# A change to a kernel

A Trainium2 kernel in Tile. Each change is traced through the code before it is run; then its result is given, and at the end why.

## The inputs

From the reference program:

~~~python
D_MODEL = 1024
BATCH = 1
SEQ = 128
DEPTH = 2
DEC_BATCH = 1
DEC_SEQ = 512
PAST_LEN = 128
GRID_W = 64
N_EVEN = (DEPTH + 1) // 2
N_ODD = DEPTH // 2
MIX_A = D_MODEL // 2
H_B = D_MODEL // 256
DH_B = 64
W_B = H_B * 2 * DH_B
H_C = D_MODEL // 128
DH_C = 64
W_C = H_C * DH_C
H_D = D_MODEL // 128
KV_D = H_D // 4
DH_D = 64
W_D = H_D * DH_D
MIX_WIDTH = MIX_A + W_B
IN_EVEN = 3 * MIX_A + 3 * W_B
IN_ODD = 3 * W_C + W_D + 2 * KV_D * DH_D
D_FF = 4 * D_MODEL
CONV_W = 3
NA_WIN_R = 8
NA_WIN_C = 16
SWA_WINDOW = 128
SWA_BLOCK = 128
Q_BLOCK = 128
DENSE_KEY_LIMIT = 2048
ROPE_BASE = 10000.0
EPS = 1e-6
NEG = -1e30
kernel_name = 'hybrid_diffusion_ctx_prefix_step'
_drawn_inputs = setup_inputs
def setup_inputs(seed: int = 0) -> dict:
    key = jax.random.key(seed)
    ks = iter(jax.random.split(key, 40))
    def nrm(shape, scale):
        return jax.random.normal(next(ks), shape, jnp.float32) * scale
    def gain(shape):
        return 1.0 + nrm(shape, 0.05)
    return {
        'x_prompt': nrm((BATCH, SEQ, D_MODEL), 1.0),
        'x_sample': nrm((DEC_BATCH, DEC_SEQ, D_MODEL), 1.0),
        'cache_diff_k': nrm((DEC_BATCH, N_EVEN, H_B, 2, PAST_LEN, DH_B), 1.0),
        'cache_diff_v': nrm((DEC_BATCH, N_EVEN, H_B, PAST_LEN, 2 * DH_B), 1.0),
        'cache_na_k': nrm((DEC_BATCH, N_ODD, H_C, PAST_LEN, DH_C), 1.0),
        'cache_na_v': nrm((DEC_BATCH, N_ODD, H_C, PAST_LEN, DH_C), 1.0),
        'cache_swa_k': nrm((DEC_BATCH, N_ODD, KV_D, PAST_LEN, DH_D), 1.0),
        'cache_swa_v': nrm((DEC_BATCH, N_ODD, KV_D, PAST_LEN, DH_D), 1.0),
        'c': nrm((DEC_BATCH, D_MODEL), 1.0),
        'c_ctx': nrm((D_MODEL,), 1.0),
        'mod_w': nrm((DEPTH, D_MODEL, 6 * D_MODEL), D_MODEL ** -0.5),
        'mod_b': nrm((DEPTH, 6 * D_MODEL), 0.02),
        'norm_mix_pre': gain((DEPTH, D_MODEL)),
        'norm_mix_post': gain((DEPTH, D_MODEL)),
        'norm_mlp_pre': gain((DEPTH, D_MODEL)),
        'norm_mlp_post': gain((DEPTH, D_MODEL)),
        'w_in_even': nrm((N_EVEN, D_MODEL, IN_EVEN), D_MODEL ** -0.5),
        'conv_w': nrm((N_EVEN, CONV_W, MIX_A), CONV_W ** -0.5),
        'lambda_q1': nrm((N_EVEN, DH_B), 0.1),
        'lambda_k1': nrm((N_EVEN, DH_B), 0.1),
        'lambda_q2': nrm((N_EVEN, DH_B), 0.1),
        'lambda_k2': nrm((N_EVEN, DH_B), 0.1),
        'subln': gain((N_EVEN, 2 * DH_B)),
        'w_in_odd': nrm((N_ODD, D_MODEL, IN_ODD), D_MODEL ** -0.5),
        'rpb': nrm((N_ODD, H_C, 2 * NA_WIN_R - 1, 2 * NA_WIN_C - 1), 0.1),
        'sink': nrm((N_ODD, H_D), 0.5),
        'w_out': nrm((DEPTH, MIX_WIDTH, D_MODEL), MIX_WIDTH ** -0.5),
        'mlp_w1': nrm((DEPTH, D_MODEL, D_FF), D_MODEL ** -0.5),
        'mlp_w2': nrm((DEPTH, D_FF, D_MODEL), D_FF ** -0.5),
    }
def setup_inputs(seed=0):
    import zlib
    import numpy as np
    out = dict(_drawn_inputs(seed))
    spreads = {}
    factors = {'lambda_q2': 8.0, 'lambda_k2': 7.97, 'subln': 18.305, 'rpb': 5.797, 'sink': 8.0}
    for name, (base, spread) in spreads.items():
        noise = np.random.default_rng([zlib.crc32(name.encode()), seed]).standard_normal(out[name].shape)
        drawn = base * np.exp(spread * noise) if base else spread * noise
        out[name] = jnp.asarray(drawn.astype(out[name].dtype))
    for name, factor in factors.items():
        out[name] = (out[name] * factor).astype(out[name].dtype)
    return out
~~~

## The kernel

This version passes the check below. Parts that the changes do not touch are left out, as marked.

~~~python
import math
from contextlib import ExitStack, contextmanager
from itertools import chain
import numpy as np
import concourse.bass as bass
import concourse.tile as tile
from concourse import mybir
from concourse.masks import make_identity
F32 = mybir.dt.float32
F32R = mybir.dt.float32r
AF = mybir.ActivationFunctionType
ALU = mybir.AluOpType
AX = mybir.AxisListType
PSUM = bass.MemoryType.PSUM
DRAM = bass.MemoryType.DRAM
P = 128
D = 1024
KC = 8
T = 640
NT = 5
NS = 4
HD = 64
EPS = 1e-6
# ... lines 24 to 29 stand in the diff
        self.tc, self.nc, self.I, self.O = tc, tc.nc, I, O
        pool = lambda name, **k: ctx.enter_context(tc.tile_pool(name=name, **k))
        self.const = pool("const", bufs=1)
        self.rowp = pool("rowp", bufs=1)
        self.stats = pool("stats", bufs=10)
        self.small = pool("small", bufs=8)
        self.wpool = pool("w", bufs=1)
        self.s10 = pool("s10", bufs=10)
        self.shared = pool("shared", bufs=1)
        self.ps = pool("ps", bufs=1, space=PSUM)
        self.dram = pool("scratch", bufs=1, space=DRAM)
        self.n = self.turn = 0
        self.begun = []
    def nm(self, s):
        self.n += 1
        return f"{s}_{self.n}"
# ... lines 46 to 58 stand in the diff
        sb, ps = self.PHASES[name]
        with self.tc.tile_pool(name=self.nm(name), bufs=1, reuse_waits="tile") as a, \
                self.tc.tile_pool(name=self.nm(name + "ps"), bufs=1, space=PSUM, reuse_waits="tile") as b:
            old = getattr(self, "cur", None)
            self.cur = (sb, ps, a, b)
            self.wide = name in ("first", "wide")
            yield
            self.cur = old
    def tk(self, name, w=1024, dt=F32, tag=None):
        sb, _, pool, _ = self.cur
        tag = tag or (name if name in sb else "t2" if w <= 512 else "ln")
        if tag in self.SHARED:
            sb, pool = self.SHARED, self.shared
        return pool.tile([P, w], dt, tag=tag, bufs=sb[tag][1], name=self.nm(name))
    def pp(self, tag):
        _, ps, _, pool = self.cur
        return pool.tile([P, ps[tag][0]], F32, tag=tag, bufs=ps[tag][1], name=self.nm(tag))
    def sm(self, name, w=8):
        return self.small.tile([P, w], F32, tag="sm", name=self.nm(name))
    def mm(self):
        self.turn += 1
        if self.wide and self.turn % 3 == 0:
            return self.po()
        return self.ps.tile([P, 512], F32, tag="mm", bufs=2, name=self.nm("mm"))
    def po(self):
        return self.ps.tile([P, 512], F32, tag="po", bufs=1, name=self.nm("po"))
    def pt(self):
        return self.ps.tile([P, 512], F32, tag="pt", name=self.nm("pt"))
    def constants(self):
        nc, I, c = self.nc, self.I, self.const
        self.ident = c.tile([P, P], F32, name="ident")
        make_identity(nc, self.ident)
        self.ones = c.tile([P, 1], F32, name="ones")
        nc.vector.memset(self.ones, 1.0)
        self.mhalf = c.tile([P, 8], F32, name="mhalf")
        nc.vector.memset(self.mhalf, -0.5)
        vr = self.tk("vr", 128)
        nc.sync.dma_start(vr[:93], I["vecs"])
        mb = self.tk("mb", 128)
        nc.sync.dma_start(mb[:96], I["modb"])
        p = self.pt()
        nc.tensor.transpose(p[:, 0:93], vr[:93, :], self.ident[:93, :93])
        self.cols = c.tile([P, 93], F32, name="cols")
        nc.vector.tensor_copy(self.cols, p[:, 0:93])
        for c0 in (16, 61):
# ... lines 104 to 112 left out
        self.silu = c.tile([P, 8, 2], F32, name="silu")
# ... lines 114 to 116 left out
        self.npre = lambda li, w: self.cols[:, 16 + (2 * li + w) * 8:24 + (2 * li + w) * 8]
        self.npost = lambda li, w: self.cols[:, 61 + (2 * li + w) * 8:69 + (2 * li + w) * 8]
        self.convw = self.cols[:, 48:60]
        self.subl = c.tile([P, 1], F32, name="subl")
        nc.vector.tensor_scalar(self.subl, self.cols[:, 60:61], 1.0 - LAM_INIT, None, ALU.mult)
        self.A = {}
        self.B = {}
        for li in range(2):
            for w in range(2):
                self.A[li, w] = c.tile([P, 2, 8], F32, name=f"A{li}{w}")
                self.B[li, w] = c.tile([P, 2, 8], F32, name=f"B{li}{w}")
# ... lines 128 to 133 left out
        nc, I, c = self.nc, self.I, self.const
# ... lines 135 to 140 left out
        pr = self.tk("pr", 128).rearrange("p (a d) -> p a d", a=2)
# ... lines 142 to 145 left out
        self.neglam = c.tile([P, 1], F32, name="neglam")
# ... lines 147 to 153 left out
        return self.wpool.tile([P, 2, 512], F32, tag="raw", bufs=3, name=self.nm("raw"))
    def unit(self, w, r0, cols, lo):
        nc = self.nc
        hl = self.wpool.tile([P, 2, 2, 512], F32R, tag="hl", bufs=4, name=self.nm("hl"))
        width = sum(n for _, n in cols)
        raw = self.raw()[:, :, :width]
        d = 0
        for c0, n in cols:
            nc.sync.dma_start(raw[:, :, d:d + n], w[r0:r0 + 256, c0:c0 + n].rearrange("(k p) n -> p k n", p=P))
            d += n
        hi = hl[:, 0, :, :width]
        nc.scalar.copy(hi, raw)
        eng = nc.vector if lo == "dve" else nc.gpsimd
        eng.tensor_tensor(hl[:, 1, :, :width], raw, hi.bitcast(F32), ALU.subtract)
        return hl
    def slab(self, w, r0, cols, lo="dve", nu=4):
        return [self.unit(w, r0 + u * 256, cols, lo) for u in range(nu)]
    def gemm_tok(self, units, lhi, llo, out, width=512):
        nc = self.nc
        nk = 2 * len(units)
        for kc in range(nk):
            u = units[kc // 2]
            hi, lo = u[:, 0, kc % 2, :width], u[:, 1, kc % 2, :width]
            nc.tensor.matmul(out, lhi(kc), hi, start=kc == 0, stop=False)
            nc.tensor.matmul(out, lhi(kc), lo, start=False, stop=False)
            nc.tensor.matmul(out, llo(kc), hi, start=False, stop=kc == nk - 1)
    def gemm_feat(self, units, m, rhi, rlo, out):
        nc = self.nc
        for kc in range(KC):
            u = units[kc // 2]
            hi = u[:, 0, kc % 2, m * P:(m + 1) * P]
            lo = u[:, 1, kc % 2, m * P:(m + 1) * P]
            nc.tensor.matmul(out, hi, rhi(kc), start=kc == 0, stop=False)
            nc.tensor.matmul(out, hi, rlo(kc), start=False, stop=False)
            nc.tensor.matmul(out, lo, rhi(kc), start=False, stop=kc == KC - 1)
    def background(self, jobs, n=1):
        for job in self.begun:
            job()
        self.begun = []
        for _ in range(n):
            if jobs:
                with self.tc.high_priority(-300):
                    self.begun.append(jobs.pop(0)())
    def weave(self, main, n_main, fill, n_fill):
        done = 0
        for i in range(n_main):
            while done * n_main < i * n_fill:
                next(fill)
                done += 1
            next(main)
        for _ in main:
# ... lines 205 to 211 stand in the diff
        n = pv.shape[2]
        b = self.modb[:, li * 48 + vec * 8 + k0:][:, :n].unsqueeze(1).to_broadcast([P, 2, n])
        cs = slice(k0, k0 + n)
        t = self.sm("t", 2 * n).rearrange("p (c k) -> p c k", c=2)
        if vec % 3 == 2:
            nc.vector.tensor_tensor(t, pv, b, ALU.add)
            g = self.npost(li, w)[:, cs].unsqueeze(1).to_broadcast([P, 2, n])
            nc.vector.tensor_tensor(t, t, g, ALU.mult)
            nc.tensor.transpose(rows, t.rearrange("p c k -> p (c k)"), self.ident)
            row = self.rowp.tile([8, P], F32, tag="grow", name=self.nm("grow"))
            nc.vector.tensor_copy(row, rows)
            gi = (li * 2 + w) * 2
# ... lines 224 to 235 stand in the diff
            s = self.silu[:, kc, c:c + 1]
            if first:
# ... lines 238 to 259 stand in the diff
        c0 = vec * 1024 + half * 512
        acc = self.tk("acc").rearrange("p (c n) -> p c n", c=2)
        for u in range(4):
            r = self.tk("mraw").rearrange("p (k n) -> p k n", k=2)
            nc.sync.dma_start(r, mw[u * 256:(u + 1) * 256, c0:c0 + 512].rearrange("(k p) n -> p k n", p=P))
            for j in range(2):
                self.mod_acc(acc, r[:, j, :], 2 * u + j, u + j == 0)
        return lambda: self.mod_sum(li, vec, half, acc)
    def mod_sum(self, li, vec, half, acc):
        nc = self.nc
        p = self.mm()
        for k in range(4):
            for c in range(2):
                nc.tensor.matmul(p[:, 2 * k + c:2 * k + c + 1], acc[:, c, k * P:(k + 1) * P], self.ones,
# ... lines 274 to 280 left out
    def new_h(self, name="h"):
        return [[self.slot(name + "hi", F32R) for _ in range(2)], [self.slot(name + "lo", F32R) for _ in range(2)]]
    def square_sum(self, x, ss, junk):
        self.nc.scalar.activation(junk, x, AF.Square, accum_out=ss)
    def normed_T(self, x, junk):
        nc = self.nc
        ss = self.sm("ss", 2)
# ... lines 288 to 298 left out
    def split(self, hi, lo, v, eng=None):
        self.nc.scalar.copy(hi, v)
        (eng or self.nc.vector).tensor_tensor(lo, v, hi.bitcast(F32), ALU.subtract)
    def pre_norm(self, x, t, li, w, H):
        nc = self.nc
        cond = 0 if t < NS else 1
        A, B = self.A[li, w][:, cond, :], self.B[li, w][:, cond, :]
        cs = slice(t * P, (t + 1) * P)
# ... lines 307 to 316 left out
    def load_gates(self, gi):
        G = []
# ... lines 319 to 323 left out
    def x_in(self, stage, t):
        if stage < 0:
            return self.I["x_sample"][t * P:(t + 1) * P, :] if t < NS else self.I["x_prompt"]
        return self.xs[stage][t * P:(t + 1) * P, :]
    def gate_first(self, Y0, t, G):
        ss = self.stats.tile([P, 2], F32, tag="yss", name=self.nm("yss"))
# ... lines 330 to 332 left out
    def post_norm(self, y0, y1, ss, t, stage, G):
# ... lines 334 to 338 left out
        nc.vector.tensor_tensor(yg, y1, G[0 if t < NS else 1][:, 512:], ALU.mult)
        r = self.rstd(ss)
        for n, y in enumerate((y0, yg)):
            c = slice(n * 512, (n + 1) * 512)
            nc.vector.scalar_tensor_tensor(x[:, c], y, r, x[:, c], ALU.mult, ALU.add)
        if stage < 3:
            nc.sync.dma_start(self.xs[stage][t * P:(t + 1) * P, :], x)
        else:
            out = self.O["y_sample"][t * P:(t + 1) * P, :] if t < NS else self.O["y_prompt"]
            nc.sync.dma_start(out, x)
        return x
    def new_y(self):
        return [self.s10.tile([P, 5, 512], F32, tag="s10", name=self.nm("yacc")) for _ in range(2)]
    def mlp(self, li, H, jobs, after):
        nc, I = self.nc, self.I
        Y = self.new_y()
        rhs = lambda part, c0, n: (lambda kc: H[part][kc // 4][:, kc % 4, c0:c0 + n])
        for b in range(4):
            F = self.new_h("f")
            for s in range(2):
                units = self.slab(I["mlp_w1"][li], 0, ((b * 1024 + s * 512, 512),), lo="dve" if b else "pool")
                for c0, n in GROUPS:
                    for m in range(4):
                        p = self.mm()
                        self.gemm_feat(units, m, rhs(0, c0, n), rhs(1, c0, n), p[:, :n])
                        q = self.tk("r", 384, tag="t3")[:, :n]
                        nc.scalar.activation(q, p[:, :n], AF.Relu)
                        hi = F[0][s][:, m, c0:c0 + n]
                        nc.scalar.activation(hi, q, AF.Square)
                        nc.vector.tensor_tensor(q, q, q, ALU.mult)
                        nc.vector.tensor_tensor(F[1][s][:, m, c0:c0 + n], q, hi.bitcast(F32), ALU.subtract)
                if b:
                    self.background(jobs)
            for n in range(2):
                units = self.slab(I["mlp_w2"][li], b * 1024, ((n * 512, 512),))
                for t in range(NT):
# ... lines 375 to 383 left out
                if b == 3 and n == 0:
                    G = self.load_gates(li * 2 + 1)
                    ss = [self.gate_first(Y[0], t, G) for t in range(NT)]
# ... lines 387 to 390 left out
    def w_out(self, li, n, gs, y, sink, lo="dve"):
        units = []
        for g in gs:
            units += self.slab(self.I["w_out"][li], g * 512, ((n * 512, 512),), lo=lo, nu=2)
        for t in range(NT):
            at = lambda part: (lambda kc: y[gs[kc // 4] * 4 + kc % 4][part][:, t * P:(t + 1) * P])
            p = self.mm()
            self.gemm_tok(units, at(0), at(1), p)
            sink(p, t)
            yield
    def w_out_part(self, li, gs, y, Y, first):
        nc = self.nc
        def sink(p, t):
            if first:
                nc.scalar.copy(Y[:, t, :], p)
            else:
                nc.vector.tensor_tensor(Y[:, t, :], Y[:, t, :], p, ALU.add)
        return self.w_out(li, 0, gs, y, sink)
    def new_y0(self):
        return self.s10.tile([P, 5, 512], F32, tag="s10", name=self.nm("yacc"))
    def rope(self, p, t, nh, out):
        nc = self.nc
        w = nh * 64
        a = self.tk("ra", w)
        b = self.tk("rb", w)
        cb = self.cos[:, t, :].unsqueeze(1).to_broadcast([P, nh, 64])
        nc.vector.tensor_tensor(a.rearrange("p (h d) -> p h d", d=64), p.rearrange("p (h d) -> p h d", d=64), cb, ALU.mult)
        v5 = lambda ap, s: ap.rearrange("p (h x s q) -> p h x s q", x=2, s=2, q=16)[:, :, :, s, :]
        sv = self.sin[:, t, :].rearrange("p (x s q) -> p x s q", x=2, s=2)
        for s in range(2):
            sb = sv[:, :, s, :].unsqueeze(1).to_broadcast([P, nh, 2, 16])
            nc.vector.tensor_tensor(v5(b, s), v5(p, 1 - s), sb, ALU.mult)
        nc.gpsimd.tensor_tensor(out, a, b, ALU.add)
    def transpose4(self, src, n=4, p=None):
        p = self.pt() if p is None else p
# ... lines 426 to 505 stand in the diff
        nc, w = self.nc, self.I["w_in_even"]
        u = self.slot("u", c=644)
        for b in (0, 513, 514, 643):
            nc.gpsimd.memset(u[:, :, b:b + 1], 0.0)
        rhs = lambda part, c0, n: (lambda kc: H[part][kc // 4][:, kc % 4, c0:c0 + n])
        for which in (2, 1, 0):
            units = self.slab(w, 0, ((which * 512, 512),), lo="pool")
            self.background(jobs)
            for m in range(4):
                if which == 0:
                    cb = self.tk("cb", 642)
                    nc.vector.tensor_scalar(cb, u[:, m, 0:642], self.convw[:, m:m + 1], None, ALU.mult)
                    for k in (1, 2):
                        nc.vector.scalar_tensor_tensor(cb, u[:, m, k:k + 642], self.convw[:, 4 * k + m:4 * k + m + 1],
                                                       cb, ALU.mult, ALU.add)
                for c0, n in GROUPS:
                    p = self.mm()
                    self.gemm_feat(units, m, rhs(0, c0, n), rhs(1, c0, n), p[:, :n])
                    parts = ((0, 256, 0),) if c0 == 0 else ((256, 256, 0), (512, 128, 2))
                    for s0, ln, off in parts:
                        pv = p[:, s0 - c0:s0 - c0 + ln]
                        uv = u[:, m, 1 + s0 + off:1 + s0 + off + ln]
                        if which == 2:
                            nc.scalar.copy(uv, pv)
                        elif which == 1:
                            nc.vector.tensor_tensor(uv, pv, uv, ALU.mult)
                        else:
                            nc.vector.tensor_tensor(u[:, m, s0:s0 + ln], pv, cb[:, s0 + off:s0 + off + ln], ALU.mult)
                    if which or m < 3 or c0 == 0:
                        yield
        yA = [self.slot("yA", F32R) for _ in range(2)]
        for m in range(4):
            self.split(yA[0][:, m, :], yA[1][:, m, :], u[:, m, 0:T])
# ... lines 539 to 600 stand in the diff
        lhs = lambda part, t: (lambda kc: H[part][kc // 4][:, kc % 4, t * P:(t + 1) * P])
        rhs = lambda part, c0, n: (lambda kc: H[part][kc // 4][:, kc % 4, c0:c0 + n])
        ckT = self.tk("ckT", 512).rearrange("p (k n) -> p k n", n=P)
        ckx = self.tk("ckx", 512, tag="e")
        nc.sync.dma_start(ckx.rearrange("p (h d) -> p h d", d=64), I["cache_na_k"].rearrange("h t d -> t h d"))
        nc.scalar.copy(ckT, self.transpose4(ckx))
        dkv = self.s10.tile([P, 2304], F32, tag="s10", name="dkv")
        dkT = dkv[:, 0:1536].rearrange("p (g n) -> p g n", g=2)
        dkx = self.tk("dkx", 256, tag="e")
        for c in range(2):
            nc.sync.dma_start(dkx.rearrange("p (g c d) -> p g c d", c=2, d=64)[:, :, c, :],
                              I["cache_swa_k"].rearrange("g t d -> t g d"))
        nc.scalar.copy(dkT[:, :, T:], self.transpose4(dkx, 2))
        dv = dkv[:, 1536:].rearrange("p (k n) -> p k n", n=P)
        self.swam = self.tk("swam", 640, tag="mask")
        nc.sync.dma_start(self.swam, I["swa_mask"])
        nc.sync.dma_start(dv[:, 5, :].rearrange("p (g d) -> p g d", d=64), I["cache_swa_v"].rearrange("g t d -> t g d"))
        units = self.slab(w, 0, ((2048, 256),), lo="pool")
        self.background(jobs)
        for t in range(NT):
# ... lines 621 to 623 left out
            k1 = self.tk("k1", 128)
# ... lines 625 to 636 left out
        def q_tiles():
            units = self.slab(w, 0, ((1536, 512),), lo="pool")
# ... lines 639 to 668 left out
        cv = self.s10.tile([P, 5, 512], F32, tag="s10", name="cv")
        cvs = self.tk("cvs", 2048).rearrange("p (j n) -> p j n", j=4)
        nc.sync.dma_start(cvs[:, 3, :].rearrange("p (h d) -> p h d", d=64), I["cache_na_v"].rearrange("h t d -> t h d"))
        fill = chain(qg, v_tiles())
        for t in range(NT):
            self.weave(self.swa_attn(t, dq, dkT, dv, yD), 8, fill, (2, 2, 2, 1, 1)[t])
        vv = self.vs.rearrange("(r c) f -> c r f", r=8)
# ... lines 676 to 679 left out
        mask = self.tk("mask", 768).rearrange("p (a n) -> p a n", a=3)
        nc.sync.dma_start(mask, I["na_mask"])
        qT, kT = self.slot("cq"), self.slot("ck")
# ... lines 683 to 697 left out
        for _ in qk_groups(0):
# ... lines 699 to 742 left out
        pT = self.tk("pT", nk).rearrange("p (c n) -> p c n", n=P)
# ... lines 744 to 766 left out
    def na_pair(self, hc, qT, kT, ckT, cv, cvs, yC, mask):
        nc = self.nc
        bias = []
# ... lines 770 to 780 left out
        for i in range(2):
            hp = slice(64 * i, 64 * i + 64)
            h = 2 * hc + i
            for j in range(4):
# ... lines 785 to 791 left out
                nx = self.sm("nx", 1)
# ... lines 793 to 804 left out
        pt = self.transpose4(y).rearrange("p j n -> p (j n)").rearrange("p (c r) -> p c r", r=8)
        hi, lo = (a[:, 0:512].rearrange("p (r c) -> p c r", r=8) for a in yC)
        self.split(hi, lo, pt)
    def swa_attn(self, t, dq, dkT, dv, yD):
        nc = self.nc
        cs = slice(t * P, (t + 1) * P)
        o = self.po()
        l, nx8 = self.sm("l"), self.sm("nx8")
        if t == 0:
            segs, m0, nk, chunks = ((0, 0, 256), (256, T, 128)), 256, 384, (0, 1, 5)
        elif t == NS:
            segs, m0, nk, chunks = ((0, 512, 128),), 0, 128, (4,)
        else:
            n = 256 if t == NS - 1 else 384
            segs, m0, nk = ((0, T, 128), (128, (t - 1) * P, n)), 0, n + 128
            chunks = (5,) + tuple(range(t - 1, t - 1 + n // P))
        for h in range(8):
            hp, hc, g = slice(64 * (h % 2), 64 * (h % 2) + 64), h // 2, h // 4
            s = self.pp("s")[:, :nk]
            for d0, k0, n in segs:
                nc.tensor.matmul(s[:, d0:d0 + n], dq[hp, hc, cs], dkT[hp, g, k0:k0 + n], start=True, stop=True)
            e = self.softmax(s, self.swam[:, m0:m0 + nk], nk, self.nsink[:, h:h + 1], nx8[:, h:h + 1], l[:, h:h + 1])
            self.p_times_v(e, nk, [dv[:, c, g * 64:g * 64 + 64] for c in chunks], o[:, h * 64:h * 64 + 64],
                           nc.scalar.copy)
            yield
        nc.vector.tensor_tensor(nx8, nx8, self.sinkb, ALU.add)
        nc.scalar.activation(nx8, nx8, AF.Exp)
        nc.vector.tensor_tensor(l, l, nx8, ALU.add)
        nc.vector.reciprocal(l, l)
        y = self.tk("y", 512)
        nc.vector.tensor_tensor(y.rearrange("p (h d) -> p h d", d=64), o.rearrange("p (h d) -> p h d", d=64),
                                l.unsqueeze(2).to_broadcast([P, 8, 64]), ALU.mult)
        self.split(yD[0][:, :, cs], yD[1][:, :, cs], self.transpose4(y))
# ... lines 838 to 847 stand in the diff
        with self.phase("mix1"):
            y, Y0 = self.mixer1(H, todo)
        with self.phase("wide"):
            self.rest(1, y, Y0, todo, [])
    def rest(self, li, y, Y0, todo, jobs):
        nc = self.nc
        H = self.new_h()
        def after(p, t):
            self.pre_norm(self.post_norm(Y0[:, t, :], p, ss[t], t, li * 2, G), t, li, 1, H)
        for _ in self.w_out_part(li, (1 - li,), y, Y0, False):
            pass
        while todo or self.begun:
            self.background(todo)
        G = self.load_gates(li * 2)
        ss = [self.gate_first(Y0, t, G) for t in range(NT)]
        for _ in self.w_out(li, 1, (0, 1), y, after, lo="pool"):
# ... lines 864 to 877 left out
_OUTS = {
# ... lines 879 to 895 left out
    ql, kl = np.arange(128)[:, None], np.arange(128)[None, :]
# ... lines 897 to 901 left out
    for i, (j, w0) in enumerate(((0, 0), (1, 8), (3, 32))):
# ... lines 903 to 910 left out
    rows = [i["c"], i["c_ctx"]]
    for li in range(2):
        rows += [i["norm_mix_pre"][li], i["norm_mlp_pre"][li]]
    rows += [i["conv_w"][0], i["subln"][0]]
    for li in range(2):
# ... lines 916 to 939 left out
    I = {k: nc.dram_tensor(k, a.shape, mybir.dt.from_np(a.dtype), kind="ExternalInput").ap() for k, a in arrays.items()}
    O = {k: nc.dram_tensor(k, s, F32, kind="ExternalOutput").ap() for k, s in _OUTS.items()}
# ... lines 942 to 946 left out
~~~

## The check

Each version is built for the chip and then run in the instruction-level simulator with its race detector on. The run must end, and the outputs must be finite and agree with the reference within bounds. A version can fail by a data race, a semaphore race, a deadlock, NaN or inf, wrong values, a read of memory that it has not written, or a refusal by the build. The simulator fills memory that was never written with NaN and refuses most reads of bytes that still belong to an earlier tile. Tile gives a tile its slot at its first write; tiles of one tag take their slots in the order in which the code first writes them, while other ready work may be reordered; a deadlock over slots is found when the kernel is built.

## Change 1, to the kernel above

~~~diff
--- before.py
+++ after.py
@@ -24,6 +24,9 @@
 NEG = -1e30
 LAM_INIT = 0.8 - 0.6 * math.exp(-0.3 * 0)
 GROUPS = ((0, 256), (256, 384))
+N_PE = 2
+X0 = 0
+LOOK = 2
 ROOT = 32.0
 class Trunk:
     def __init__(self, ctx, tc, I, O):
@@ -46,13 +49,13 @@
     def slot(self, name, dt=F32, c=640):
         t = self.s10.tile([P, 4, c], dt, tag="s10", name=self.nm(name))
         return t
-    SHARED = {"t2": (512, 4), "ln": (1024, 4)}
+    SHARED = {"t2": (512, 4)}
     PHASES = {
-        "first": ({"x0": (1024, 5), "acc1": (256, 2)}, {"acc": (512, 2), "tp": (512, 2)}),
-        "mix0": ({"ckT": (512, 1), "cv0": (512, 1), "e": (640, 5), "pT": (640, 3), "cb": (642, 1)}, {"big": (1024, 2)}),
-        "mix1": ({"cvs": (2048, 1), "e": (512, 3), "pT": (512, 2), "mask": (768, 1), "win": (384, 1), "bias": (1024, 2), "ckT": (512, 1)},
+        "first": ({"x0": (1024, 1), "acc1": (512, 4), "mw": (2048, 4), "ab": (8, 16)}, {"acc": (512, 2), "tp": (512, 2)}),
+        "mix0": ({"ln": (1024, 3), "ck0": (512, 1), "v0": (768, 2), "e": (640, 4), "pT": (640, 3), "cb": (642, 1)}, {"big": (1024, 2)}),
+        "mix1": ({"ln": (1024, 4), "cvs": (2048, 1), "e": (512, 3), "pT": (512, 2), "mask": (768, 1), "win": (384, 1), "bias": (1024, 2), "ckT": (512, 1)},
                  {"s": (512, 2), "pe": (512, 2)}),
-        "wide": ({"G": (1024, 2), "x": (1024, 3), "t3": (512, 6)}, {"tp": (512, 4)}),
+        "wide": ({"ln": (1024, 4), "G": (1024, 2), "x": (1024, 3), "t3": (512, 6)}, {"tp": (512, 4)}),
     }
     @contextmanager
     def phase(self, name):
@@ -205,7 +208,7 @@
             pass
         for _ in range(n_fill - done):
             next(fill)
-    def mod_dest(self, li, vec, k0, ps, rows=None):
+    def mod_dest(self, li, vec, k0, ps, rows=None, out=None):
         nc = self.nc
         w, is_scale = vec // 3, vec % 3 == 1
         pv = ps.rearrange("p (k c) -> p c k", c=2)
@@ -224,12 +227,15 @@
             for c in range(2):
                 nc.sync.dma_start(self.grow[gi + c, k0 * P:(k0 + 4) * P].rearrange("(k n) -> k n", n=P),
                                     row[4 * c:4 * c + 4, :])
-        elif is_scale:
-            nc.vector.tensor_tensor(t, pv, b, ALU.add)
-            g = self.npre(li, w)[:, cs].unsqueeze(1).to_broadcast([P, 2, n])
-            nc.vector.scalar_tensor_tensor(self.A[li, w][:, :, cs], t, 1.0, g, ALU.add, ALU.mult)
         else:
-            nc.vector.tensor_tensor(self.B[li, w][:, :, cs], pv, b, ALU.add)
+            if out is None:
+                out = (self.A if is_scale else self.B)[li, w][:, :, cs]
+            if is_scale:
+                nc.vector.tensor_tensor(t, pv, b, ALU.add)
+                g = self.npre(li, w)[:, cs].unsqueeze(1).to_broadcast([P, 2, n])
+                nc.vector.scalar_tensor_tensor(out, t, 1.0, g, ALU.add, ALU.mult)
+            else:
+                nc.vector.tensor_tensor(out, pv, b, ALU.add)
     def mod_acc(self, acc, w, kc, first):
         nc = self.nc
         for c in range(2):
@@ -238,22 +244,30 @@
                 nc.vector.tensor_scalar(acc[:, c, :], w, s, None, ALU.mult)
             else:
                 nc.vector.scalar_tensor_tensor(acc[:, c, :], w, s, acc[:, c, :], ALU.mult, ALU.add)
-    def mod_chunk(self, k):
-        nc = self.nc
-        w = [self.tk("mw").rearrange("p (k n) -> p k n", n=P) for _ in range(2)]
-        for i in range(2):
-            c0 = i * 1024 + k * P
-            nc.sync.dma_start(w[i], self.I["mod_w"][0][:, c0:c0 + P].rearrange("(k p) n -> p k n", p=P))
-        p = self.pt()
-        for kc in range(KC):
-            nc.tensor.matmul(p[:, 0:2], w[1][:, kc, :], self.silu[:, kc, :], start=kc == 0, stop=kc == KC - 1)
-        self.mod_dest(0, 1, k, p[:, 0:2])
-        acc = self.tk("acc1", 256).rearrange("p (c n) -> p c n", c=2)
-        for kc in range(KC):
-            self.mod_acc(acc, w[0][:, kc, :], kc, kc == 0)
-        for c in range(2):
-            nc.tensor.matmul(p[:, 2 + c:3 + c], acc[:, c, :], self.ones, start=True, stop=True)
-        self.mod_dest(0, 0, k, p[:, 2:4])
+    def mod_load(self, k):
+        nc = self.nc
+        w = self.tk("mw", 2048).rearrange("p (k v n) -> p k v n", v=2, n=P)
+        for v in (1, 0):
+            c0 = v * 1024 + k * P
+            nc.sync.dma_start(w[:, :, v, :], self.I["mod_w"][0][:, c0:c0 + P].rearrange("(k p) n -> p k n", p=P))
+        return w.rearrange("p k v n -> p k (v n)")
+    def mod_chunk(self, k, w):
+        nc = self.nc
+        p = self.pt() if k % 3 == 2 else self.pp("tp")
+        acc = self.tk("acc1", 512).rearrange("p (c n) -> p c n", c=2)
+        for kc in range(N_PE, KC):
+            self.mod_acc(acc, w[:, kc, :], kc, kc == N_PE)
+        out = []
+        for v in (1, 0):
+            for kc in range(N_PE):
+                nc.tensor.matmul(p[:, 2 * v:2 * v + 2], w[:, kc, v * P:(v + 1) * P], self.silu[:, kc, :],
+                                 start=kc == 0, stop=False)
+            for c in range(2):
+                nc.tensor.matmul(p[:, 2 * v + c:2 * v + c + 1], acc[:, c, v * P:(v + 1) * P], self.ones,
+                                 start=N_PE == 0, stop=True)
+            out.append(self.tk("ab", 2))
+            self.mod_dest(0, v, k, p[:, 2 * v:2 * v + 2], out=out[-1].unsqueeze(2))
+        return out
     def mod_slab(self, li, vec, half):
         nc = self.nc
         mw = self.I["mod_w"][li]
@@ -426,80 +440,110 @@
         for k in range(n):
             self.nc.tensor.transpose(p[:, k * P:(k + 1) * P], src[:, k * P:(k + 1) * P], self.ident)
         return p[:, :n * P].rearrange("p (k n) -> p k n", n=P)
-    def qkv0_evac(self, which, p, t, dst):
-        nc, O = self.nc, self.O
-        if which == 2:
-            nc.scalar.copy(dst[:, t, :], p)
-            if t == NS:
-                nc.sync.dma_start(O["new_diff_v"].rearrange("h t d -> t h d"),
-                                    dst[:, t, :].rearrange("p (h d) -> p h d", d=128))
-            return
-        q = self.tk("qk", 512)
+    def new_head(self, h):
+        nc, I = self.nc, self.I
+        k = self.s10.tile([P, 2304], F32R, tag="s10", name=self.nm("k0"))
+        v = self.tk("v0", 768).rearrange("p (t d) -> p t d", d=P)
+        nc.sync.dma_start(v[:, 5, :], I["cache_diff_v"][h])
+        return dict(h=h, q=self.qS[:, h % 2].rearrange("p (m n) -> p m n", m=2),
+                    kA=k[:, 0:1536].rearrange("p (m n) -> p m n", m=2), kl=k[:, 1536:], v=v, qk={})
+    def stack(self, hd, t0, n, p):
+        nc = self.nc
+        q, kA, kl = hd["q"], hd["kA"], hd["kl"]
+        pq, pk = p[:, 0:n * P], p[:, n * P:(n + 2) * P]
+        cq = slice(t0 * P, (t0 + n) * P)
+        ck = slice(t0 * P, (t0 + 2) * P)
+        for m in range(2):
+            own, other = slice(64 * m, 64 * m + 64), slice(64 - 64 * m, 128 - 64 * m)
+            nc.scalar.mul(q[own, m, cq], pq[own], 0.125)
+            nc.vector.scalar_tensor_tensor(q[other, m, cq], pq[own], 0.125, q[own, m, cq].bitcast(F32),
+                                           ALU.mult, ALU.subtract)
+            nc.scalar.copy(kA[own, m, ck], pk[own])
+            nc.scalar.copy(kA[other, m, ck], pk[own])
+            nc.vector.tensor_tensor(kl[own, ck], pk[own], kA[own, m, ck].bitcast(F32), ALU.subtract)
+    def head_evac(self, hd, t, p):
+        nc, O, h = self.nc, self.O, hd["h"]
+        nc.scalar.copy(hd["v"][:, t, :], p[:, 256:384])
+        qk = self.tk("qk", 256)
+        hd["qk"][t] = qk
         if t < NS:
-            self.rope(p, t, 8, q)
+            self.rope(p[:, 0:256], t, 4, qk)
+            if t % 2 == 0:
+                return
+            a = hd["qk"][t - 1]
+            src = (a[:, 0:P], qk[:, 0:P], a[:, P:], qk[:, P:])
         else:
-            nc.scalar.copy(q, p)
-            if which == 1:
-                nc.sync.dma_start(O["new_diff_k"].rearrange("h m t d -> t (h m) d"),
-                                    q.rearrange("p (a d) -> p a d", d=64))
-        nc.scalar.mul(dst[:, :, t * P:(t + 1) * P], self.transpose4(q), 0.125 if which == 0 else 1.0)
+            nc.vector.tensor_copy(qk, p[:, 0:256])
+            nc.sync.dma_start(O["new_diff_k"][h].rearrange("m t d -> t m d"), qk[:, P:].rearrange("p (m d) -> p m d", d=64))
+            nc.sync.dma_start(O["new_diff_v"][h], hd["v"][:, t, :])
+            src = (qk[:, 0:P], self.ck0[:, h * P:(h + 1) * P], qk[:, P:])
+        pt = self.pt()
+        for i, x in enumerate(src):
+            nc.tensor.transpose(pt[:, i * P:(i + 1) * P], x, self.ident)
+        self.stack(hd, t - t % 2, len(src) - 2, pt)
+    def head_cols(self, h):
+        return tuple((1536 + 512 * i + P * h, P) for i in range(3))
+    def qkv_head(self, H, h, out):
+        units = self.slab(self.I["w_in_even"], 0, self.head_cols(h), lo="pool")
+        lhs = lambda part, t: (lambda kc: H[part][kc // 4][:, kc % 4, t * P:(t + 1) * P])
+        hd = self.new_head(h)
+        out.append(hd)
+        for t in range(NT):
+            p = self.mm()
+            self.gemm_tok(units, lhs(0, t), lhs(1, t), p[:, :384], width=384)
+            self.head_evac(hd, t, p)
+            yield
     def start(self):
         nc = self.nc
         self.constants()
-        H, qT = self.new_h(), self.slot("qT")
+        H = self.new_h()
         xT = [self.slot("xT") for _ in range(2)]
-        xt = [self.tk("x0") for _ in range(NT)]
+        xt = []
+        for _ in range(2):
+            s = self.s10.tile([P, 2, D], F32, tag="s10", name=self.nm("x0"))
+            xt += [s[:, 0, :], s[:, 1, :]]
+        xt.append(self.tk("x0"))
         for t in range(NT):
-            nc.scalar.dma_start(xt[t], self.x_in(-1, t))
+            nc.sync.dma_start(xt[t], self.x_in(-1, t))
+            if t == X0:
+                w0 = self.mod_load(0)
         for t in range(NT):
             cs = slice(t * P, (t + 1) * P)
             p = self.normed_T(xt[t], [self.tk("junk", 512) for _ in range(2)])
             nc.scalar.copy(xT[0][:, :, cs], p[0])
-            nc.vector.tensor_copy(xT[1][:, :, cs], p[1])
+            nc.scalar.copy(xT[1][:, :, cs], p[1])
         ps = [self.mm() if t < 3 else self.pp("acc") for t in range(NT)]
+        ab = [self.mod_chunk(0, w0)]
         for k in range(KC):
-            self.mod_chunk(k)
+            while len(ab) < min(KC, k + LOOK + 1):
+                ab.append(self.mod_chunk(len(ab), self.mod_load(len(ab))))
+            A, B = ab[k]
             hi, lo = (H[i][k // 4][:, k % 4, :] for i in range(2))
             for c, cs in enumerate((slice(0, 512), slice(512, 640))):
                 v = xT[k // 4][:, k % 4, cs]
-                nc.scalar.activation(v, v, AF.Identity, bias=self.B[0, 0][:, c, k:k + 1],
-                                     scale=self.A[0, 0][:, c, k:k + 1])
+                nc.scalar.activation(v, v, AF.Identity, bias=B[:, c:c + 1], scale=A[:, c:c + 1])
             self.split(hi, lo, xT[k // 4][:, k % 4, :], nc.gpsimd)
             if k % 2 == 0:
-                u = self.unit(self.I["w_in_even"], k * P, ((1536, 512),), "pool")
+                u = self.unit(self.I["w_in_even"], k * P, self.head_cols(0), "pool")
             for t in range(NT):
                 cs = slice(t * P, (t + 1) * P)
                 first, last = k == 0, k == KC - 1
-                nc.tensor.matmul(ps[t], hi[:, cs], u[:, 0, k % 2], start=first, stop=False)
-                nc.tensor.matmul(ps[t], hi[:, cs], u[:, 1, k % 2], start=False, stop=False)
-                nc.tensor.matmul(ps[t], lo[:, cs], u[:, 0, k % 2], start=False, stop=last)
+                nc.tensor.matmul(ps[t][:, :384], hi[:, cs], u[:, 0, k % 2, :384], start=first, stop=False)
+                nc.tensor.matmul(ps[t][:, :384], hi[:, cs], u[:, 1, k % 2, :384], start=False, stop=False)
+                nc.tensor.matmul(ps[t][:, :384], lo[:, cs], u[:, 0, k % 2, :384], start=False, stop=last)
         self.late_constants()
-        for t in range(NT):
-            self.qkv0_evac(0, ps[t], t, qT)
-        return H, qT
-    def mixer0(self, H, qT, jobs):
-        nc, I = self.nc, self.I
-        w = I["w_in_even"]
-        lhs = lambda part, t: (lambda kc: H[part][kc // 4][:, kc % 4, t * P:(t + 1) * P])
-        kT, v = self.slot("kT"), self.s10.tile([P, 5, 512], F32, tag="s10", name="v0")
-        ckT = self.tk("ckT", 512).rearrange("p (k n) -> p k n", n=P)
-        cv = self.tk("cv0", 512)
-        ck = self.tk("ck0", 512, tag="e")
-        nc.sync.dma_start(ck.rearrange("p (a d) -> p a d", d=64), I["cache_diff_k"].rearrange("h m t d -> t (h m) d"))
-        nc.sync.dma_start(cv.rearrange("p (a d) -> p a d", d=128), I["cache_diff_v"].rearrange("h t d -> t h d"))
-        nc.scalar.copy(ckT, self.transpose4(ck))
-        for which, dst in ((1, kT), (2, v)):
-            units = self.slab(w, 0, ((1536 + which * 512, 512),), lo="pool")
-            self.background(jobs, which)
-            for t in range(NT):
-                p = self.mm()
-                self.gemm_tok(units, lhs(0, t), lhs(1, t), p)
-                self.qkv0_evac(which, p, t, dst)
+        return H, ps
+    def mixer0(self, H, jobs):
+        nc = self.nc
         yB = [self.slot("yB", F32R) for _ in range(2)]
-        out = []
+        out, heads = [], [self.head0]
         conv = self.conv_branch(H, jobs, out)
-        for t, n in ((4, 3), (0, 7), (1, 7), (2, 6), (3, 6)):
-            self.weave(self.diff_attn(t, qT, kT, ckT, v, cv, yB), 4, conv, n)
+        for h in range(4):
+            fill, n = (chain(self.qkv_head(H, h + 1, heads), conv), 5) if h < 3 else (conv, 0)
+            n += (6, 6, 6, 11)[h]
+            self.weave(self.diff_attn(heads[h], yB), 6, fill, n)
+            if h < 3:
+                self.background(jobs)
         yA, Y0 = out
         return [(y[0][:, k, :], y[1][:, k, :]) for y in (yA, yB) for k in range(4)], Y0
     def conv_branch(self, H, jobs, out):
@@ -539,62 +583,65 @@
         out += [yA, self.new_y0()]
         yield
         yield from self.w_out_part(0, (0,), [(yA[0][:, k, :], yA[1][:, k, :]) for k in range(4)], out[1], True)
-    def diff_attn(self, t, qT, kT, ckT, v, cv, yB):
-        nc = self.nc
-        lat = t < NS
-        nk = 640 if lat else 128
-        cs = slice(t * P, (t + 1) * P)
-        l = self.sm("l").rearrange("p (h m) -> p h m", m=2)
+    def diff_attn(self, hd, yB):
+        nc = self.nc
+        h, q, kA, kl, v = (hd[n] for n in ("h", "q", "kA", "kl", "v"))
+        l = self.sm("l", 10).rearrange("p (m t) -> p m t", m=2)
+        y = self.tk("y0", 640, tag="e")
         o = self.po()
-        for h in range(4):
+        for t in (4, 0, 1, 2, 3):
+            lat = t < NS
+            cs = slice(t * P, (t + 1) * P)
             pr = []
             for m in range(2):
-                q = qT[64 * m:64 * m + 64, h, cs]
+                own = slice(64 * m, 64 * m + 64)
                 s = self.pp("big")
-                if lat:
-                    nc.tensor.matmul(s[:, 0:512], q, kT[64 * m:64 * m + 64, h, 0:512], start=True, stop=True)
-                    nc.tensor.matmul(s[:, 512:640], q, ckT[64 * m:64 * m + 64, h, :], start=True, stop=True)
-                else:
-                    nc.tensor.matmul(s[:, 0:128], q, kT[64 * m:64 * m + 64, h, cs], start=True, stop=True)
+                segs = ((0, 384, 128), (384, 640, 512)) if lat else ((512, 768, 0),)
+                for k0, k1, d in segs:
+                    nc.tensor.matmul(s[:, d:d + k1 - k0], q[:, m, cs], kA[:, m, k0:k1], start=True, stop=False)
+                    nc.tensor.matmul(s[:, d:d + k1 - k0], q[own, m, cs], kl[own, k0:k1], start=False, stop=True)
+                if m == 0:
+                    po = o[:, cs] if lat else s[:, 512:640]
+                s = s[:, 128:768] if lat else s[:, 128:256]
+                nk = 640 if lat else 128
                 nx = self.sm("nx", 1)
-                nc.vector.tensor_reduce(nx, s[:, :nk], AX.X, ALU.max, negate=True)
+                nc.vector.tensor_reduce(nx, s, AX.X, ALU.max, negate=True)
                 e = self.tk("e", nk)
-                nc.scalar.activation(e, s[:, :nk], AF.Exp, bias=nx, accum_out=l[:, h, m:m + 1])
+                nc.scalar.activation(e, s, AF.Exp, bias=nx, accum_out=l[:, m, t:t + 1])
                 pr.append(e)
             rc = self.sm("rc", 1)
-            nc.vector.reciprocal(rc, l[:, h, 1:2])
-            nc.vector.scalar_tensor_tensor(rc, l[:, h, 0:1], self.neglam, rc, ALU.mult, ALU.mult)
+            nc.vector.reciprocal(rc, l[:, 1, t:t + 1])
+            nc.vector.scalar_tensor_tensor(rc, l[:, 0, t:t + 1], self.neglam, rc, ALU.mult, ALU.mult)
             nc.vector.scalar_tensor_tensor(pr[0], pr[1], rc, pr[0], ALU.mult, ALU.add)
             pd = self.tk("pT", nk).rearrange("p (c n) -> p c n", n=P)
-            nchunk = nk // P
-            pt = self.transpose4(pr[0], min(4, nchunk))
-            nc.scalar.copy(pd[:, 0:min(4, nchunk), :], pt)
+            nc.scalar.copy(pd[:, 0:min(4, nk // P), :], self.transpose4(pr[0], min(4, nk // P)))
             if lat:
-                pt = self.transpose4(pr[0][:, 512:640], 1)
-                nc.vector.tensor_copy(pd[:, 4:5, :], pt)
-            for c in range(nchunk):
-                if lat:
-                    vv = v[:, c, h * P:(h + 1) * P] if c < 4 else cv[:, h * P:(h + 1) * P]
-                else:
-                    vv = v[:, t, h * P:(h + 1) * P]
-                nc.tensor.matmul(o[:, h * P:(h + 1) * P], pd[:, c, :], vv, start=c == 0, stop=c == nchunk - 1)
+                nc.vector.tensor_copy(pd[:, 4:5, :], self.transpose4(pr[0][:, 512:640], 1))
+            order = (0, 1, 2, 3, 5) if lat else (4,)
+            for i, c in enumerate(order):
+                nc.tensor.matmul(po, pd[:, i, :], v[:, c, :], start=i == 0, stop=i == len(order) - 1)
+            if not lat:
+                nc.scalar.copy(y[:, 512:640], po)
             yield
-        r0 = self.sm("r0", 4)
-        nc.vector.reciprocal(r0, l[:, :, 0])
-        ss = self.sm("ss", 4)
-        yb = self.tk("yb", 512)
-        for h in range(4):
-            nc.scalar.activation(yb[:, h * P:(h + 1) * P], o[:, h * P:(h + 1) * P], AF.Square, scale=r0[:, h:h + 1],
-                                 accum_out=ss[:, h:h + 1])
+        r0 = self.sm("r0", 5)
+        nc.vector.reciprocal(r0, l[:, 0, :])
+        ss = self.sm("ss", 5)
+        for t in range(NT):
+            src = o[:, t * P:(t + 1) * P] if t < NS else y[:, 512:640]
+            nc.scalar.activation(self.tk("junk", P), src, AF.Square, scale=r0[:, t:t + 1], accum_out=ss[:, t:t + 1])
         nc.gpsimd.tensor_scalar(ss, ss, 1.0 / P, EPS, ALU.mult, ALU.add)
-        nc.gpsimd.tensor_tensor(ss, ss, self.mhalf[:, :4], ALU.pow)
+        nc.gpsimd.tensor_tensor(ss, ss, self.mhalf[:, :5], ALU.pow)
         nc.vector.tensor_tensor(ss, ss, r0, ALU.mult)
-        nc.vector.tensor_tensor(yb.rearrange("p (h d) -> p h d", d=P), o.rearrange("p (h d) -> p h d", d=P),
-                                ss.unsqueeze(2).to_broadcast([P, 4, P]), ALU.mult)
-        p = self.transpose4(yb)
-        nc.scalar.activation(yB[0][:, :, cs], p, AF.Copy, scale=self.subl)
-        nc.vector.scalar_tensor_tensor(yB[1][:, :, cs], p, self.subl, yB[0][:, :, cs].bitcast(F32),
-                                       ALU.mult, ALU.subtract)
+        y3 = y.rearrange("p (t d) -> p t d", d=P)
+        nc.vector.tensor_tensor(y3[:, 0:4, :], o.rearrange("p (t d) -> p t d", d=P),
+                                ss[:, 0:4].unsqueeze(2).to_broadcast([P, 4, P]), ALU.mult)
+        nc.vector.tensor_scalar(y3[:, 4, :], y3[:, 4, :], ss[:, 4:5], None, ALU.mult)
+        for c0, n in ((0, 4), (512, 1)):
+            p = self.transpose4(y[:, c0:], n).rearrange("p k n -> p (k n)")
+            hi, lo = (yB[i][:, h, c0:c0 + n * P] for i in range(2))
+            nc.scalar.activation(hi, p, AF.Copy, scale=self.subl)
+            nc.vector.scalar_tensor_tensor(lo, p, self.subl, hi.bitcast(F32), ALU.mult, ALU.subtract)
+        yield
     def mixer1(self, H, jobs):
         nc, I, O = self.nc, self.I, self.O
         w = I["w_in_odd"]
@@ -838,10 +885,17 @@
     def run(self):
         jobs = lambda li, vecs: [lambda v=v, h=h: self.mod_slab(li, v, h) for v in vecs for h in range(2)]
         with self.phase("first"):
-            H, qT = self.start()
+            H, ps = self.start()
+            self.qS = self.s10.tile([P, 2, 1280], F32R, tag="s10", name="qS")
         todo = jobs(0, (2, 4, 3))
         with self.phase("mix0"):
-            y, Y0 = self.mixer0(H, qT, todo)
+            self.ck0 = self.tk("ck0", 512)
+            self.nc.sync.dma_start(self.ck0.rearrange("p (a d) -> p a d", d=64),
+                                   self.I["cache_diff_k"].rearrange("h m t d -> t (h m) d"))
+            self.head0 = self.new_head(0)
+            for t in range(NT):
+                self.head_evac(self.head0, t, ps[t])
+            y, Y0 = self.mixer0(H, todo)
         with self.phase("wide"):
             H = self.rest(0, y, Y0, todo, jobs(0, (5,)) + jobs(1, (1, 0, 2)))
             todo = jobs(1, (4, 3, 5))
~~~

### Trace

1. Hunks, in order:
- Constants `N_PE = 2`, `X0 = 0`, `LOOK = 2`.
- `ln` leaves `SHARED`; new tags `mw` (4), `acc1` (4), `ab` (16), `ck0`, `v0` (2); `e` drops to 4.
- `mod_dest` gains `out`.
- `mod_load`/`mod_chunk`: two groups in one PSUM bank, results in `ab`.
- `new_head`, `stack`, `head_evac`, `qkv_head`: per-head q/k hi-lo tiles; tags `s10`, `t2`, `hl`, `mm`, `pt`.
- `start`: lookahead over chunks; returns `ps`.
- `mixer0`: weave per head, counts `(6, 6, 6, 11)`.
- `diff_attn`: per head, banks `big`, `po`, `pt`.
- `run`: `qS`, `ck0`, evacuation of `ps` inside `mix0`.

2. `mod_chunk` flags. For v=1, kc=0 writes `p[:, 2:4]` with start, kc=1 adds, and the two `ones` matmuls add to columns 2 and 3 (`start=N_PE == 0` is False). Does the start of v=0 spoil v=1? The Trainium skill, "PSUM — Partial Sum Buffer", states that a start clears the written-bits of the bank, not the data. Group v=1 is complete before v=0 starts, so its sums stand. `for v in (1, 0)` gives `out = [scale, shift]`, matching `A, B = ab[k]`. Shapes: `pv` is [P,2,1], and `out[-1].unsqueeze(2)` is [P,2,1].

3. Tags in `first`. `ab`: 8 chunks × 2 = 16 tiles, 16 slots. At k=0 chunks 0..2 exist, at k=5 all eight; each `mw` and `acc1` tile is freed inside its own chunk. `s10`: H 4, xT 2, x0 2, then `qS` makes 9 of 10. Whether `normed_T` asks for tag `ln`, now absent from `first`, lies in lines left out.

4. `ps` across phases. `ps[3]` and `ps[4]` come from `self.pp("acc")`, a pool of `first`, and are read by `head_evac` in `mix0`. How the builder treats a read after the pool's exit under `reuse_waits="tile"` is not in the printed lines; the point stays open.

5. Key layout. t=1 calls `stack(hd, 0, 2, pt)`: `pq` = 0:256, `pk` = 256:512, `ck` = 0:256. t=3 gives `ck` = 256:512. t=4 has three sources, n=1: `pq` = 0:128, `pk` = 128:384, `ck` = 512:768, cache keys at 512:640 and prompt keys at 640:768. All 768 columns of `kA` and `kl` and all 640 of `q` are written. Latent segments land at `s[:, 128:512]` (bank 0) and `s[:, 512:768]` (bank 1), so `s[:, 128:768]` holds keys 0..639, paired with `order = (0, 1, 2, 3, 5)`; `v[:, 5, :]` is loaded in `new_head`. The prompt tile reads `s[:, 128:256]`, keys 640:768, with `v[:, 4, :]`. The first matmul gives (q_hi + q_lo)·k_hi over 128 rows and the second q_hi·k_lo over 64. The indices agree.

6. Operands in `stack`. The vector ops take one PSUM input `pq[own]` or `pk[own]` and one SBUF input on the same partitions `own`. No GpSimd op touches PSUM: `rope` adds `a` and `b`, both SBUF.

7. `t2` (4 slots). First writes run ra0, rb0, qk0, ra1, rb1, qk1. When qk1 is written the live set is qk0, ra1, rb1, qk1: four, an exact fit.

8. Yield counts. `diff_attn` yields 5 + 1 = 6. `conv_branch` yields 8 (which=2), 8 (which=1), 7 (which=0, by `if which or m < 3 or c0 == 0`), 1, then 5 from `w_out_part`: 29. The weave takes 6+6+6+11 = 29, as the old 3+7+7+6+6. `qkv_head` yields 5, so n = 11 for each h. No generator runs dry.

9. Where each weave leaves `conv`. For h=0, fill steps 1..5 are `qkv_head(1)`, steps 6..11 are conv yields 1..6. Yield 1 follows m=0, c0=0; yield 2 m=0, c0=256; yield 6 m=2, c0=256. The two groups of m=3 for which=2 are not yet emitted when the weave for h=0 ends.

10. `hl` slots. `self.wpool.tile(..., tag="hl", bufs=4)`, and `slab` takes `nu=4` units, so one slab fills the tag. The slab of `qkv_head(1)` has its last reader at t=4, before conv's slab is written, so that handover works. Conv's which=2 slab then holds all four slots, and `gemm_feat` reads `units[kc // 2]` for kc 0..7, so m=3 needs every unit. For h=1 the first fill step enters `qkv_head(H, 2, heads)`, whose first line is `units = self.slab(...)`: four new `hl` tiles. Can any be given a slot? Only after conv's m=3 matmuls have read the old units.

11. Can the m=3 groups be moved ahead? Each begins with `p = self.mm()`. In `mix0`, `self.wide` is False, so `mm()` always returns tag `mm`, 2 slots. In code order the `mm` tiles of h=1 are five from `qkv_head(2)`, and only then the tile for conv yield 7. Tiles of one tag are first written in code order. The first write of the `qkv_head(2)` tile at t=0 is `matmul(out, lhi(kc), hi, start=kc == 0, ...)`, which reads `hi` of new unit 0. The cycle: new unit 0 waits for an `hl` slot; the slot waits for conv's m=3 matmuls; their `mm` tile waits for the first write of the earlier `mm` tile; that write waits for new unit 0. No schedule breaks it. The same cut recurs after h=1, at conv yield 12, in the middle of the which=1 slab (yields 9..16).

12. Remaining places. `s10` in `mix0` at the end of head 0: H 4, `qS`, two `k0`, `u`, `yB` 2 = 10, and head 2's `k0` takes the slot of head 0. `q=self.qS[:, h % 2]` is rewritten for h+2 only during the weave of h+1, after head h's readers. `po` for the prompt tile is bank 1 of the m=0 `big` tile, started fresh and copied to `y[:, 512:640]` before its reads. SBUF per phase, counting `ln`: `first` about 45 KiB, `mix0` about 40 KiB, both under the unchanged 48.5 KiB of `mix1`.

13. Weighing. The `hl`/`mm` cycle of steps 10 and 11 follows from printed lines and holds on every schedule; a slot deadlock is found at build, before any simulation could show a race or wrong value. The open points of steps 3 and 4 could give an earlier refusal, but they rest on unseen lines. The forecast is a deadlock over slots, reported when the kernel is built.

Verdict before the run: it deadlocks (chance of passing: 5 in 100).

### Result

The version deadlocked.

~~~text
DeadlockException: Deadlock detected!
Tile hl_269_1522 (needed by I-1527, InstTensorCopy from kernel.py::168) is waiting for a slot of tag 'hl' of pool 'w' (bufs=4); all of that tag's slots are held by hl_201_1146, hl_203_1151, hl_205_1156, hl_207_1161.
Tile raw_276_1544 (needed by I-1545, InstDMACopy from kernel.py::165) is waiting for a slot of tag 'raw' of pool 'w' (bufs=3); all of that tag's slots are held by raw_270_1523, raw_272_1530, raw_274_1537.
Tile v0_399_2250 (needed by I-2251, InstDMACopy from kernel.py::447) is waiting for a slot of tag 'v0' of pool 'mix0_114' (bufs=2); all of that tag's slots are held by v0_158_859, v0_278_1551.
Tile e_326_1875 (needed by I-1876, InstActivation from kernel.py::610) is waiting for a slot of tag 'e' of pool 'mix0_114' (bufs=4); all of that tag's slots are held by e_290_1641, e_309_1759, e_323_1866, y0_258_1496.
Tile big_352_2020 (needed by I-2021, InstMatmult from kernel.py::601) is waiting for a slot of tag 'big' of pool 'mix0ps_115' (bufs=2); all of that tag's slots are held by big_324_1868, big_349_2011.
Tile acc_373_2169 (needed by I-2172, InstTensorScalarPtr from kernel.py::244) is waiting for a slot of tag 'ln' of pool 'mix0_114' (bufs=3); all of that tag's slots are held by acc_252_1470, acc_343_1960, mraw_374_2170.
If the tiles on a line above must be live at the same time, raise bufs= for their tag or give some of them another tag.
  line 996, in kernel: with tile.TileContext(nc, schedule_with_timeline_sim=True) as tc:
~~~

## Trying a fix

Steps 10 and 11 found this: hl_269_1522 is the first unit of head 2's slab, and hl_201_1146, hl_203_1151, hl_205_1156 and hl_207_1161 are the which=2 slab of `conv_branch`. The cuts set by `(6, 6, 6, 11)` must fall between slabs.

~~~diff
--- before.py
+++ after.py
@@ -541,5 +541,5 @@
         for h in range(4):
             fill, n = (chain(self.qkv_head(H, h + 1, heads), conv), 5) if h < 3 else (conv, 0)
-            n += (6, 6, 6, 11)[h]
+            n += (8, 8, 8, 5)[h]
             self.weave(self.diff_attn(heads[h], yB), 6, fill, n)
             if h < 3:
~~~

The cuts now follow conv yields 8, 16 and 24, each after a slab's last matmul; the final 5 yields keep the total at 29. `yA` now arrives during head 2: `qS`, two `k0`, `u`, two `yB` and two `yA` take 8 of the 10 `s10` slots once H is free, and `Y0` makes 9. The other waits look like consequences. Wrong values or a race hidden by the build failure remain the main risk. Chance of passing: 77 in 100.

The patched version stopped with an error in the simulator.

~~~text
RuntimeError: I-272: start=False matmul into tp_48_255 outside an open accumulation group in that PSUM bank (none started, already stopped, or the data belongs to another group): missing start=True?
~~~

### A second try, on top of the first

The slot deadlock is gone: the build ended, and the simulator now shows a fault that it hid. Tile `tp_48_255` is the `p` of chunk 0. After it come the `acc1` tile (256), 12 instructions of `mod_acc` (257 to 268), the two `silu` matmuls (269, 270) and the two `ones` matmuls (271, 272). The first `ones` matmul, on column 2, has `stop=True` and ends the group opened over `p[:, 2:4]`, so I-272 on column 3 adds with `start=False` outside an open group. The change's `mod_chunk` brought this in, and v=0 repeats it. Each column needs its own start, sum and stop. The `silu` products are split by column.

~~~diff
--- before.py
+++ after.py
@@ -260,10 +260,10 @@
         out = []
         for v in (1, 0):
-            for kc in range(N_PE):
-                nc.tensor.matmul(p[:, 2 * v:2 * v + 2], w[:, kc, v * P:(v + 1) * P], self.silu[:, kc, :],
-                                 start=kc == 0, stop=False)
             for c in range(2):
-                nc.tensor.matmul(p[:, 2 * v + c:2 * v + c + 1], acc[:, c, v * P:(v + 1) * P], self.ones,
-                                 start=N_PE == 0, stop=True)
+                pc = p[:, 2 * v + c:2 * v + c + 1]
+                for kc in range(N_PE):
+                    nc.tensor.matmul(pc, w[:, kc, v * P:(v + 1) * P], self.silu[:, kc, c:c + 1],
+                                     start=kc == 0, stop=False)
+                nc.tensor.matmul(pc, acc[:, c, v * P:(v + 1) * P], self.ones, start=N_PE == 0, stop=True)
             out.append(self.tk("ab", 2))
             self.mod_dest(0, v, k, p[:, 2 * v:2 * v + 2], out=out[-1].unsqueeze(2))
~~~

Every group now covers one column: start at kc=0, add kc=1, then add the `ones` product and stop, before the next group starts. A later start clears only written-bits, so finished columns keep their data. Each chunk issues 4 more matmuls and takes no new tile, so the slot counts stand. I-272 lies early in the run, so the per-head attention has not been simulated yet; a value fault or a race there is the remaining risk. Chance of passing: 77 in 100.

The patched version passed the check.

The passing run confirms that both patches together meet the check; the patched version was not run on a chip. The first cures the deadlock. The last only quiets the check, since it computes the same sums in groups that the simulator accepts. The last gives up the two-column `silu` matmuls; the first moves conv steps to earlier heads. "Each column needs its own start, sum and stop" claims too much. "The cuts set by `(6, 6, 6, 11)` must fall between slabs" also claims too much: only the first two cuts must, since no head's slab is loaded after the third.

## Why change 1 failed

The deadlock rule comes from the code and the check's slot rule: one slab takes every `hl` slot, and readers emitted after another slab's use need `mm` tiles that are first written after that slab's own, so here all its readers must be emitted before another slab begins. Before the change, no other `hl` slab was emitted between conv's yields.

The second fault has its own rule. For the simulator, and for matmuls issued as in this kernel, on the same partitions of one PSUM bank, a stop closes the accumulation group, and a later matmul with `start=False` there is refused until a new start opens a group, even on a column that the group's start covered. The kernel before the change kept its `silu` sum and its one-column `ones` sums as separate groups, the latter with `start=True, stop=True`.

The Trainium skill, "PSUM — Partial Sum Buffer", states that on trn2 the flag for the last matmul has no observable effect and that a matmul without the first flag adds where the written-bit is set. By that page the refused order would have given the same sums on the chip, so this second rule is the check's.

On a chip. The build stops while the instructions are being ordered, so no program exists and nothing reaches a chip.

The trace in hindsight. Steps 9 to 11 decided the first run; the `mm` link in step 11 remains inferred, as that message does not name `mm`. Step 2 missed the second fault: it checked the start flags and let two `ones` matmuls each stop one shared group, which the simulator refused. One detail of step 1 is false: `acc1` is not a new tag, since `first` already had it as `(256, 2)` and the change resizes it to `(512, 4)`; no later step rests on this. Step 11's second cut, at yield 12, is absent from the patched version, whose cuts are 8, 16 and 24. The open points of steps 3 and 4, a possible `ln` request and the read of `ps` in `mix0`, are settled for the check by the pass. The key layout of step 5 agrees with the passing outputs.

To carry over. When generators that each load a weight slab filling all slots of one tag are interleaved, count the yields and check that every switch to another slab's loader falls after the last reader of the open slab, unless the readers left over can still be scheduled ahead of the new slab; a shared tag such as `mm`, first written in code order, prevents that. In an accumulation group, check the stops as well as the starts: for matmuls issued as in this kernel, on the same partitions of one PSUM bank, the simulator refuses one with `start=False` after the group's stop until a new start opens a group.
